# A change to a kernel

A Trainium2 kernel in Tile for eight cores. Each change is traced through the code before it is run; then its result is given, and at the end why.

## The inputs

From the reference program:

~~~python
D_MODEL = 2048
BATCH = 1
SEQ = 256
DEPTH = 1
GDN_HEADS = 8
GDN_DK = D_MODEL // 16
GDN_DV = D_MODEL // GDN_HEADS
GDN_QK = GDN_HEADS * GDN_DK
GDN_V = GDN_HEADS * GDN_DV
CONV_WIDTH = 4
RET_HEADS = 8
RET_DK = D_MODEL // 16
RET_DV = D_MODEL // RET_HEADS
RET_QK = RET_HEADS * RET_DK
RET_V = RET_HEADS * RET_DV
ROPE_BASE = 10000.0
CHUNK = 64
D_FF = ((8 * D_MODEL // 3 + 255) // 256) * 256
EPS = 1e-6
IN_SPLITS = (2 * GDN_QK + GDN_V, GDN_V, GDN_HEADS, GDN_HEADS,
             RET_QK, RET_QK, RET_V, RET_V, D_MODEL, D_MODEL)
N_IN = sum(IN_SPLITS)
kernel_name = "hybrid_gdn_retention_gated_merge"
_drawn_inputs = setup_float32
def setup_float32(seed: int = 0) -> dict:
    key = jax.random.key(0)
    ks = jax.random.split(key, 16)
    f32 = jnp.float32
    x = jax.random.normal(ks[0], (BATCH, SEQ, D_MODEL), f32)
    norm1_w = 1.0 + 0.02 * jax.random.normal(ks[1], (DEPTH, D_MODEL), f32)
    w_in = jax.random.normal(ks[2], (DEPTH, D_MODEL, N_IN), f32) * D_MODEL ** -0.5
    conv_w = jax.random.normal(ks[3], (DEPTH, CONV_WIDTH, 2 * GDN_QK + GDN_V), f32) * CONV_WIDTH ** -0.5
    a_log = jnp.log(jax.random.uniform(ks[4], (DEPTH, GDN_HEADS), f32, 1.0, 16.0))
    dt = jnp.exp(jax.random.uniform(ks[5], (DEPTH, GDN_HEADS), f32, float(np.log(1e-3)), float(np.log(1e-1))))
    dt_bias = dt + jnp.log(-jnp.expm1(-dt))
    gdn_norm_w = 1.0 + 0.02 * jax.random.normal(ks[6], (DEPTH, GDN_DV), f32)
    ret_norm_w = 1.0 + 0.02 * jax.random.normal(ks[7], (DEPTH, RET_V), f32)
    w_out = jax.random.normal(ks[8], (DEPTH, D_MODEL, D_MODEL), f32) * D_MODEL ** -0.5
    norm2_w = 1.0 + 0.02 * jax.random.normal(ks[9], (DEPTH, D_MODEL), f32)
    w_gate = jax.random.normal(ks[10], (DEPTH, D_MODEL, D_FF), f32) * D_MODEL ** -0.5
    w_up = jax.random.normal(ks[11], (DEPTH, D_MODEL, D_FF), f32) * D_MODEL ** -0.5
    w_down = jax.random.normal(ks[12], (DEPTH, D_FF, D_MODEL), f32) * D_FF ** -0.5
    norm_f_w = 1.0 + 0.02 * jax.random.normal(ks[13], (D_MODEL,), f32)
    return {"x": x, "norm1_w": norm1_w, "w_in": w_in, "conv_w": conv_w, "a_log": a_log,
            "dt_bias": dt_bias, "gdn_norm_w": gdn_norm_w, "ret_norm_w": ret_norm_w,
            "w_out": w_out, "norm2_w": norm2_w, "w_gate": w_gate, "w_up": w_up,
            "w_down": w_down, "norm_f_w": norm_f_w}
def setup_float32(seed=0):
    import zlib
    import numpy as np
    out = dict(_drawn_inputs(seed))
    spreads = {}
    factors = {'norm1_w': 3.097,
     'gdn_norm_w': 26.863,
     'ret_norm_w': 26.787,
     'norm2_w': 12.971,
     'norm_f_w': 7.703}
    for name, (base, spread) in spreads.items():
        noise = np.random.default_rng([zlib.crc32(name.encode()), seed]).standard_normal(out[name].shape)
        drawn = base * np.exp(spread * noise) if base else spread * noise
        out[name] = __import__('jax').numpy.asarray(drawn.astype(out[name].dtype))
    for name, factor in factors.items():
        out[name] = (out[name] * factor).astype(out[name].dtype)
    return out
def setup_inputs():
    return {k: jnp.asarray(v).astype(jnp.bfloat16) for k, v in setup_float32(0).items()}
~~~

## The kernel

This version passes the check below. Parts that the changes do not touch are left out, as marked.

~~~python
import heapq
from collections import deque
from contextlib import ExitStack, nullcontext
import numpy as np
import ml_dtypes
import concourse.bass as bass
import concourse.tile as tile
from concourse import mybir
BF = mybir.dt.bfloat16
F32 = mybir.dt.float32
A = mybir.AluOpType
AF = mybir.ActivationFunctionType
PE = mybir.EngineType.PE
CORES = ("core_a", "core_b", "hbm")
EPS = 1e-6
FLIGHT = 4
D = 2048
FF = 704
def input_shard_spec():
    col = (None, None, CORES)
    return {
        "w_out": col,
        "w_gate": col,
        "w_up": col,
        "w_down": col,
        "ret_norm_w": (None, CORES),
        "norm2_w": (None, CORES),
        "norm_f_w": (CORES,),
    }
# ... lines 30 to 52 left out
class Pacer:
    def __init__(self):
        self.t = 0.0
        self.jobs = deque()
        self.due = []
        self.n = 0
    def at(self, delay, fn):
        self.n += 1
        heapq.heappush(self.due, (self.t + delay, self.n, fn))
    def _due(self):
        while self.due and self.due[0][0] <= self.t:
            heapq.heappop(self.due)[2]()
    def add(self, *jobs):
        self.jobs.extend(jobs)
    def step(self):
        self._due()
        while self.jobs:
            try:
                self.t += next(self.jobs[0])
                return True
            except StopIteration:
                self.jobs.popleft()
                self._due()
        return False
    def fill(self, ns):
        end = self.t + ns
        while self.t < end and self.step():
            pass
    def until(self, cond):
        while not cond():
            if not self.step():
                if cond() or not self.due:
                    break
                t, _, fn = heapq.heappop(self.due)
                self.t = max(self.t, t)
                fn()
def kernel(tc: tile.TileContext, ins: dict, outs: list) -> None:
# ... lines 90 to 98 left out
    V, S_, P_, T = nc.vector, nc.scalar, nc.gpsimd, nc.tensor
    pace = Pacer()
# ... lines 101 to 109 left out
    ):
        mixall = [kp.tile([128, 8, 256], BF, name=f"mixall{t}") for t in range(2)]
        hall = [kp.tile([128, 8, 256], BF, name=f"hall{t}") for t in range(2)]
        hss = [kp.tile([128, 8, 2], BF, name=f"hss{t}") for t in range(2)]
        wab = kp.tile([128, 8, 32], BF, name="wab")
# ... lines 115 to 117 left out
        ) as cc:
            def gather(idx, dst, src, cc=cc, ns=3000):
                inc = cc.remote_dma_broadcast_einops(
                    dst[:], src, remote_sem=cc.sems[idx], repeat="R p f -> S p R f"
                )
                cc.wait_inc(cc.sems[idx], inc, acquire=[dst[:]], expected_ns=ns)
            rows1 = wk.tile([16, 128], BF, name="rows1")
            ident_t = wk.tile([128, 128], BF, name="ident")
# ... lines 126 to 128 left out
            xt = [wp.tile([128, D], BF, name=f"x{t}", offset=110592 + 4096 * t) for t in range(2)]
            sp_last = [None]
            def spq(dst, src):
                with tc.issue_after(sp_last[0].ins) if sp_last[0] else nullcontext():
                    sp_last[0] = nc.sync.dma_start(dst, src)
                return sp_last[0]
            def load_x(hf):
                for t in range(2):
                    (S_.dma_start if t > hf else spq)(
                        xt[t][:, hf * 1024 : (hf + 1) * 1024],
                        x[0, t * 128 : (t + 1) * 128, hf * 1024 : (hf + 1) * 1024],
                    )
            load_x(0)
            stream = []
            def bulk(dst, src, flight=4):
                d = spq(dst, src)
                if len(stream) >= flight:
                    tc.add_manual_dep(
                        d.ins,
                        stream[-flight].ins.name,
                        mybir.DependencyInfo(
                            mybir.DependencyClass.Sync, mybir.DependencyReason.DATA
                        ),
                        reason="bulk in flight",
                    )
                stream.append(d)
                return d
            pid = nc.partition_id()
            wc = wp.tile([128, 16, 768], BF, name="wc", offset=0)
            wt = wp.tile([128, 16, 1280], BF, name="wt", offset=24576)
            def load_in(dst, c0, off, n, ks=(0, 8), step=8):
                for k0 in ks:
                    bulk(
                        dst[:, k0 : k0 + step, c0 : c0 + n],
                        w_in[0, k0 * 128 : (k0 + step) * 128, bass.ds(off + pid * n, n)].rearrange(
                            "(k p) c -> p k c", p=128
                        ),
                    )
            load_in(wc, 256, 2048, 256, (0, 4), 4)
            wab_own = wk.tile([128, 2, 16], BF, name="wab_own")
# ... lines 169 to 172 left out
            alog_b = wk.tile([128, 2], BF, name="alog_b")
# ... lines 174 to 178 left out
            rows2 = wk.tile([4, 512], BF, name="rows2")
# ... lines 180 to 182 left out
            small = wk.tile([128, 256], BF, name="small")
# ... lines 184 to 187 left out
            rotab = wk.tile([128, 769], BF, name="rotab")
# ... lines 189 to 194 left out
            gw = wk.tile([128, 256], BF, name="gw")
            rw = wk.tile([128, 256], BF, name="rw")
            rows3 = wk.tile([2, 128], BF, name="rows3")
# ... lines 198 to 203 left out
            wo = wk.tile([128, 16, 256], BF, name="wo")
            for k0 in (0, 8):
                bulk(
                    wo[:, k0 : k0 + 8, :],
                    ins["w_out"][0, k0 * 128 : (k0 + 8) * 128, :].rearrange("(k p) c -> p k c", p=128),
                )
            warm = wp.tile([128, 512], BF, name="warm", offset=118784)
            V.memset(warm[:], 0.0)
            warm_ps = pd.tile([128, 512], F32, name="dps")
            for _ in range(6):
                T.matmul(warm_ps[:], warm[:, 0:128], warm[:], start=True, stop=True)
            cst = wk.tile([128, 4], F32, name="cst")
# ... lines 216 to 218 left out
            ones = wk.tile([128, 1], BF, name="ones")
# ... lines 220 to 222 left out
            def rsqrt(out_, in_, n):
                rk_i[0] = P_.tensor_tensor(out_, in_, cst[:, 0:n], A.pow)
            cols1 = wk.tile([128, 16], F32, name="cols1")
            uT = wp.tile([128, 16, 256], BF, name="uT", offset=118784)
            st = wk.tile([128, 12], F32, name="st")
            ms, rs1, hr1 = st[:, 4:6], st[:, 6:8], st[:, 8:10]
            def xhalf(hf, t):
                half = xt[t][:, hf * 1024 : (hf + 1) * 1024]
                sq = wp.tile([128, 1024], BF, name=f"sq{hf}{t}", offset=65536 + 2048 * (2 * hf + t))
                acc = st[:, 2 * hf + t : 2 * hf + t + 1]
                ts = slice(t * 128, (t + 1) * 128)
                nv = 8 if hf else 5
                tp = pm.tile([128, nv, 128], BF, name="pmt")
                ta = pd.tile([128, 8 - nv, 128], BF, name="dps") if nv < 8 else None
                if hf + t == 0:
                    rows_ps = pm.tile([128, 16], BF, name="pmt")
                    T.transpose(rows_ps[:], rows1[0:16, :], ident[0:16, 0:16])
                    V.tensor_copy(cols1[:], rows_ps[:])
                for kk in range(8):
                    o_ = tp[:, kk, :] if kk < nv else ta[:, kk - nv, :]
                    T.transpose(o_, half[:, kk * 128 : (kk + 1) * 128], ident)
                ev = V.tensor_tensor(
                    uT[:, hf * 8 : hf * 8 + nv, ts],
                    tp[:],
# ... lines 247 to 249 left out
                if hf == 0 and t:
                    with tc.issue_after(ev.ins):
                        V.tensor_tensor_reduce(sq[:], half, half, 1.0, 0.0, A.mult, A.add, acc)
                elif hf == 0:
# ... lines 254 to 262 left out
            def job_c(c0s, evacs):
                pss = [pd.tile([128, 256], F32, name="dps") for _ in c0s]
                for h4 in range(4):
                    for c0, ps in zip(c0s, pss):
                        for k in range(h4 * 4, h4 * 4 + 4):
                            T.matmul(
                                ps[:], wc[:, k, c0 : c0 + 128], uT[:, k, :], start=(k == 0), stop=(k == 15)
                            )
                            yield 131
                for ps, ev in zip(pss, evacs):
                    ev(ps)
            def job_t(t, c0, ev):
                ps = pd.tile([128, 256], F32, name="dps")
                for k in range(16):
                    T.matmul(
                        ps[:],
                        uT[:, k, t * 128 : (t + 1) * 128],
                        wt[:, k, c0 : c0 + 256],
                        start=(k == 0),
                        stop=(k == 15),
                    )
                    yield 131
                ev(ps)
            late = {}
            def ev_v(j):
                def f(ps):
                    late["v", j] = scaled(ps, last["ksT" if j else "kacc_i"])
                return f
            vjob = job_c([256, 384], [ev_v(0), ev_v(1)])
# ... lines 292 to 302 left out
            def pair_of(src, n, name):
                hl = wk.tile([128, 2 * n], BF, name=name)
                V.tensor_copy(hl[:, 0:n], src)
                last["pair"] = V.tensor_tensor(hl[:, n : 2 * n], src, hl[:, 0:n], A.subtract)
                return hl
            def spread(ps, hl, n, c, rhs):
                for i in range(2):
                    col = hl[:, i * n + c : i * n + c + 1]
                    T.matmul(ps, col.to_broadcast([128, 128]), rhs, start=(i == 0), stop=(i == 1))
            with tc.high_priority():
                rs1_hl = pair_of(rs1, 2, "rs1hl")
            xo = wk.tile([128, 2, 256], BF, name="xo")
            for t in range(2):
                P_.tensor_copy(xo[:, t, :], xt[t][:, bass.ds(pid * 256, 256)])
            rrow = wk.tile([128, 256], F32, name="rrow")
            cols = wk.tile([128, 16], F32, name="cols")
            ksT = wk.tile([128, 256], BF, name="ksT")
            qsT = wk.tile([128, 256], BF, name="qsT")
            vsT = wk.tile([128, 2, 256], BF, name="vsT")
            def scaled(ps, after=None):
                pp = rt.tile([128, 256], F32, name="pp", bufs=3)
                with tc.high_priority(), tc.issue_after(after.ins) if after else nullcontext():
                    V.tensor_tensor(pp[:], ps[:], rrow[:], A.mult)
                return pp
            def conv(pp, r0, after=None):
                acc = rt.tile([128, 256], F32, name="cacc", bufs=3)
                w3 = cols[:, r0 + 3 : r0 + 4]
                if r0 and not after:
                    S_.activation(acc[:], pp[:], AF.Copy, scale=w3)
                else:
                    with tc.issue_after(after.ins) if after else nullcontext():
                        V.tensor_scalar(acc[:], pp[:], w3, None, A.mult)
                for j in range(1, 4):
                    w = cols[:, r0 + 3 - j : r0 + 4 - j]
                    with tc.issue_after(last["ghl"].ins) if j == 2 and not r0 else nullcontext():
                        i = V.scalar_tensor_tensor(
                            acc[:, j:256], pp[:, 0 : 256 - j], w, acc[:, j:256], A.mult, A.add
# ... lines 340 to 343 left out
            def conv_silu(pp, r0, dst, after=None):
                acc = conv(pp, r0, after)
                with tc.issue_after(last["tab"].ins):
                    S_.activation(dst, acc[:], AF.Silu)
            def ev_k(ps):
                last["k_ps"] = ps
            def k_side(ps):
                rr_ps = pm.tile([128, 256], F32, name="pmt")
                for t in range(2):
                    spread(rr_ps[:, t * 128 : (t + 1) * 128], rs1_hl, 2, t, ident)
                with tc.high_priority():
                    last["rr"] = V.tensor_copy(rrow[:], rr_ps[:])
                    last["kpp"] = scaled(ps)
            def ev_q(ps):
                late["q"] = scaled(ps)
# ... lines 359 to 361 left out
            cv_ps = pm.tile([128, 16], BF, name="pmt")
# ... lines 363 to 366 left out
            ab_ps = pm.tile([128, 2, 16], F32, name="pmt")
            def ab_mm(t):
                for k in range(16):
                    T.matmul(
                        ab_ps[:, t, :],
                        uT[:, k, t * 128 : (t + 1) * 128],
                        wab[:, k // 2, (k % 2) * 16 : (k % 2 + 1) * 16],
                        start=(k == 0),
                        stop=(k == 15),
                    )
# ... lines 377 to 380 left out
            alog = wk.tile([128, 2], F32, name="alog")
            with tc.issue_after(last["sq"].ins):
                S_.copy(alog[:], alog_b[:])
            ab = wk.tile([128, 2, 2], F32, name="ab")
# ... lines 385 to 391 left out
            gs = wk.tile([128, 26], F32, name="gs")
# ... lines 393 to 412 left out
            th = wk.tile([128, 256], F32, name="th")
# ... lines 414 to 419 left out
            rot = [wk.tile([128, 256], BF, name=f"rot{s}") for s in range(2)]
            sc = wk.tile([128, 384], BF, name="sc")
            ready = set()
            pend = []
            def when(keys, fn):
                if all(k in ready for k in keys):
                    fn()
                else:
                    pend.append((keys, fn))
            at_t = {}
            def mark(key):
                ready.add(key)
                at_t[key] = pace.t
                for it in [p for p in pend if all(k in ready for k in p[0])]:
                    pend.remove(it)
                    it[1]()
            def ev_r(s):
                def f(ps):
                    raw = rt.tile([128, 256], BF, name="rraw", bufs=1)
                    hold = nullcontext() if s or "ZY" not in last else tc.issue_after(last["ZY"].ins)
                    with nullcontext() if s else tc.high_priority(), hold:
                        V.tensor_tensor(raw[:], ps[:], rrow[:], A.mult)
                    t1 = rt.tile([128, 256], BF, name="rt1", bufs=1)
                    P_.tensor_tensor(t1[:], raw[:], rotab[:, 0:256], A.mult)
                    t2 = rt.tile([128, 256], BF, name="rt2", bufs=2)
                    if s:
# ... lines 446 to 449 left out
                        V.tensor_tensor(rot[s][:], t1[:], t2[:], A.add)
                    else:
                        P_.tensor_tensor(t2[0:64, :], raw[64:128, :], rotab[64:128, 256:512], A.mult)
                        P_.tensor_tensor(t2[64:128, :], raw[0:64, :], rotab[0:64, 256:512], A.mult)
# ... lines 454 to 456 left out
                    if 0 in ready and 1 in ready:
                        pace.at(3900, scores)
                return f
            def scores():
                rq, rk_ = rot
                sc_ps = pm.tile([128, 384], F32, name="pmt")
                T.matmul(sc_ps[:, 0:256], rk_[:, 0:128], rq[:], start=True, stop=True)
                T.matmul(sc_ps[:, 256:384], rk_[:, 128:256], rq[:, 128:256], start=True, stop=True)
                V.tensor_tensor(sc[:, 0:256], sc_ps[:, 0:256], rotab[:, 512:768], A.mult)
                V.tensor_tensor(sc[:, 256:384], sc_ps[:, 256:384], rotab[:, 512:640], A.mult)
                ready.add("sc")
                for fn in waiting:
                    pace.at(2200, fn)
            waiting = []
            rv = [wk.tile([128, 256], BF, name=f"rv{t}") for t in range(2)]
            pb = [wk.tile([128, 256], BF, name=f"pb{t}") for t in range(2)]
            def ev_rv(t):
                def f(ps):
                    S_.activation(rv[t][:], ps[:], AF.Copy, scale=st[:, 6 + t : 7 + t])
                    if "sc" in ready:
                        pace.at(1500, lambda: ob(t))
                    elif t == 0:
                        waiting.append(lambda: ob(0))
                    else:
                        waiting.append(lambda: pace.at(5000, lambda: ob(1)))
                return f
            def ob(t):
                ob_ps = pm.tile([128, 256], F32, name="pmt")
                if t == 0:
                    T.matmul(ob_ps[:], sc[:, 0:128], rv[0][:], start=True, stop=True)
                else:
                    T.matmul(ob_ps[:], sc[:, 128:256], rv[0][:], start=True, stop=False)
                    T.matmul(ob_ps[:], sc[:, 256:384], rv[1][:], start=False, stop=True)
                with tc.high_priority() if t == 0 else nullcontext():
                    bst = rt.tile([128, 6], F32, name="bst")
                    V.bn_stats(bst[:], ob_ps[:])
                    mv = rt.tile([128, 4], F32, name="mv")
# ... lines 494 to 496 left out
                    obn = rt.tile([128, 256], BF, name="obn")
                    V.tensor_scalar(obn[:], ob_ps[:], mv[:, 0:1], mv[:, 3:4], A.subtract, A.mult)
                    V.scalar_tensor_tensor(pb[t][:], obn[:], 0.5, rw[:], A.mult, A.mult)
                mark(("pb", t))
            gt = [[wk.tile([128, 256], BF, name=f"gt{i}{t}") for i in range(4)] for t in range(2)]
            m1 = [wk.tile([128, 256], BF, name=f"m1{t}") for t in range(2)]
            def ev_g(t, i):
                def f(ps):
                    if i % 2 == 0:
                        S_.activation(gt[t][i][:], ps[:], AF.Silu, scale=st[:, 6 + t : 7 + t])
                    else:
                        S_.activation(gt[t][i][:], ps[:], AF.Tanh, scale=st[:, 8 + t : 9 + t])
                    if i == 1:
                        P_.tensor_tensor(m1[t][:], gt[t][0][:], gw[:], A.mult)
                        P_.tensor_tensor(gt[t][1][:], gt[t][1][:], m1[t][:], A.mult)
                        P_.tensor_tensor(m1[t][:], gt[t][1][:], m1[t][:], A.add)
                        mark(("m1", t))
                    if i == 3:
                        mx = rt.tile([128, 256], BF, name="mx")
                        def send():
                            mx_ps = pm.tile([128, 256], BF, name="pmt")
                            for j in range(2):
                                T.transpose(
                                    mx_ps[:, j * 128 : (j + 1) * 128], mx[:, j * 128 : (j + 1) * 128], ident
                                )
                            mxT = wk.tile([128, 256], BF, name=f"mxT{t}")
                            with tc.high_priority():
                                S_.copy(mxT[:], mx_ps[:])
                            gather(t, mixall[t], mxT[:])
                            pace.at((3400, 4400)[t], lambda: out_proj(t))
                        def mix():
                            with tc.high_priority():
                                V.scalar_tensor_tensor(
                                    gt[t][2][:], gt[t][3][:], 1.0, gt[t][2][:], A.add, A.mult
                                )
                                V.tensor_tensor(mx[:], gt[t][0][:], gt[t][2][:], A.add)
                            pace.at(max(at_t["ga", t] + 2300, at_t["pb", t] + 3100, pace.t + (1350, 1600)[t]) - pace.t, send)
                        when([("ga", t), ("sb", t)], mix)
                    if i == 2:
                        def gate_b():
                            with tc.high_priority() if t == 0 else nullcontext():
                                V.tensor_tensor(gt[t][2][:], gt[t][2][:], pb[t][:], A.mult)
                            mark(("sb", t))
                        when([("pb", t)], gate_b)
                return f
            h1 = [wk.tile([128, 2, 128], BF, name=f"h1_{t}") for t in range(2)]
            rs2 = [wk.tile([128, 128], F32, name=f"rs2_{t}") for t in range(2)]
            cols2 = wk.tile([128, 2], F32, name="cols2")
            xoT = wk.tile([128, 2, 256], BF, name="xoT")
            xc = wk.tile([128, 2, 256], F32, name="xc")
            def out_proj(t):
                ps = pd.tile([128, 2, 128], F32, name="dps")
# ... lines 549 to 558 left out
                hpay = wk.tile([128, 256], BF, name=f"hpay{t}")
                hsp = wk.tile([128, 2], BF, name=f"hsp{t}")
# ... lines 561 to 571 left out
                sq = rt.tile([128, 2, 128], BF, name="hsq")
                S_.activation(sq[:], h1[t][:], AF.Square)
                def send():
                    q_ps = pm.tile([128, 2], F32, name="pmt")
                    for j in range(2):
                        T.matmul(q_ps[:, j : j + 1], sq[:, j, :], ones[:], start=True, stop=True)
                    V.tensor_copy(hsp[:], q_ps[:])
                    gather(4 + t, hss[t], hsp[:])
                    ready.add(("hall", t))
                pace.at(1900, send)
            def rstd2(t):
                r2 = rt.tile([128, 4], F32, name="r2")
                V.reduce_sum(r2[:, 0:1], hss[t][:], axis=mybir.AxisListType.XY)
                V.tensor_scalar(r2[:, 1:2], r2[:, 0:1], 1.0 / D, EPS, A.mult, A.add)
                rsqrt(r2[:, 2:3], r2[:, 1:2], 1)
                hl = pair_of(r2[:, 2:3], 1, f"r2hl{t}")
                def f():
                    rp = pm.tile([128, 128], F32, name="pmt")
                    spread(rp[:], hl, 1, 0, ident)
                    V.tensor_copy(rs2[t][:], rp[:])
                return f
# ... lines 593 to 608 left out
            msl = wk.tile([128, 128], BF, name="msl")
            msl0 = wk.tile([128, 128], BF, name="msl0")
            muif = wk.tile([128, 128], BF, name="muif")
# ... lines 612 to 614 left out
            mk = {l: wk.tile([128, 256], BF, name=f"mk{l}") for l in (1, 2, 3)}
# ... lines 616 to 618 left out
            g_ps = pm.tile([128, 258], F32, name="pmt")
# ... lines 620 to 625 left out
            gsb = wk.tile([128, 3], F32, name="gsb")
            dd = wp.tile([128, 256], F32, name="dd", offset=110592)
            lexp = wp.tile([128, 256], BF, name="lexp", offset=110592 + 2048)
            eg, ek = gs[:, 8:10], gs[:, 10:11]
            egrow = wk.tile([128, 128], BF, name="egrow")
            lm = wk.tile([128, 2, 128], BF, name="lm")
            lm0 = wk.tile([128, 2, 128], BF, name="lm0")
            lmT = wk.tile([128, 2, 128], BF, name="lmT")
# ... lines 634 to 659 left out
            ss_ps = pm.tile([128, 2], F32, name="pmt")
            pace.fill(1500)
            kk_ps = pm.tile([128, 2, 128], F32, name="pmt")
# ... lines 663 to 665 left out
            with tc.high_priority():
                sqk = rt.tile([128, 256], BF, name="sqk")
# ... lines 668 to 673 left out
            attT = wk.tile([128, 2, 128], BF, name="attT")
            qgB = wk.tile([128, 128], BF, name="qgB")
            qe = wk.tile([128, 2], F32, name="qe")
            def lm_side():
                lt_ps = pm.tile([128, 2, 128], BF, name="pmt")
                for t in range(2):
                    T.transpose(lt_ps[:, t, :], lm[:, t, :], ident)
                V.tensor_tensor(lmT[:], lt_ps[:], ident.unsqueeze(1).to_broadcast([128, 2, 128]), A.add)
            def q_side():
                qk_ps = pm.tile([128, 2, 128], F32, name="pmt")
# ... lines 684 to 688 left out
                sqq = rt.tile([128, 256], BF, name="sqk")
                P_.tensor_tensor(sqq[:], qsT[:], qsT[:], A.mult)
                def norm():
                    qs_ps = pm.tile([128, 2], F32, name="pmt")
                    for t in range(2):
                        T.matmul(
                            qs_ps[:, t : t + 1], sqq[:, t * 128 : (t + 1) * 128], ones[:], start=True, stop=True
                        )
                    V.tensor_scalar(qe[:], qs_ps[:], EPS, 4.0 * 128.0 * EPS, A.add, A.mult)
                pace.at(2000, norm)
            kss, rk2, rk = gs[:, 12:14], gs[:, 14:16], gs[:, 16:18]
            nbr, br, cB = gs[:, 18:20], gs[:, 20:22], gs[:, 22:23]
            with tc.high_priority():
# ... lines 702 to 704 left out
                an = wk.tile([128, 2, 128], BF, name="an")
                P = wk.tile([128, 2, 128], BF, name="P")
# ... lines 707 to 722 left out
            wfb = wk.tile([128, 256], BF, name="wfb")
# ... lines 724 to 730 left out
            pace.fill(1500)
            pace.at(2500, lm_side)
            pt_ps = pm.tile([128, 2, 128], BF, name="pmt")
            for t in range(2):
                T.transpose(pt_ps[:, t, :], P[:, t, :], ident)
            PT = wk.tile([128, 2, 128], BF, name="PT")
# ... lines 737 to 739 left out
            ant = wk.tile([128, 2, 128], BF, name="ant")
            def ant_side():
                ant_ps = pm.tile([128, 2, 128], BF, name="pmt")
                for t in range(2):
                    T.transpose(ant_ps[:, t, :], an[:, t, :], ident)
                with tc.high_priority():
                    S_.copy(ant[:], ant_ps[:])
                for l in range(1, 4):
                    level(l, False)
                    level(l, True)
                cl[4] = an
            pace.at(1750, ant_side)
            def level(l, tr):
                c = wp.tile(
                    [128, 2, 128],
                    BF,
                    name=f"cl{int(tr)}{l}",
                    offset=(116224 if tr else 113664) + 512 * l,
                )
                P_.tensor_tensor(
                    c[:],
                    mk[l][:, 128 * tr : 128 * tr + 128].unsqueeze(1).to_broadcast([128, 2, 128]),
                    (ant if tr else an)[:],
                    A.mult,
                )
                (clt if tr else cl)[l] = c
            identb = ident.unsqueeze(1).to_broadcast([128, 2, 128])
            def mm2(ps, o, lhs, rhs):
                for t in range(2):
                    T.matmul(ps[:, o + t, :], lhs[:, t, :], rhs[:, t, :], start=True, stop=True)
                pace.t += 130
            def pair():
                return (
                    pg.tile([128, 4, 128], F32, name="gX"),
                    pg.tile([128, 4, 128], F32, name="gY"),
                )
            kSc = wk.tile([128, 128], BF, name="kSc")
            bv = [wk.tile([128, 256], BF, name=f"bv{t}") for t in range(2)]
            def v_side(t):
                v_ps = pm.tile([128, 256], BF, name="pmt")
                for j in range(2):
                    T.transpose(
                        v_ps[:, j * 128 : (j + 1) * 128], vsT[:, j, t * 128 : (t + 1) * 128], ident
                    )
                S_.activation(bv[t][:], v_ps[:], AF.Copy, scale=br[:, t : t + 1])
                if t:
                    return
                kt_ps = pm.tile([128, 128], BF, name="pmt")
                T.transpose(kt_ps[:], ksT[:, 0:128], ident)
                S_.activation(kSc[:], kt_ps[:], AF.Copy, scale=ek)
            def conv_q():
                conv_silu(late["q"], 4, qsT[:])
                pace.at(3500, q_side)
            def conv_v(j):
                conv_silu(late["v", j], 8 + 4 * j, vsT[:, j, :], None if j else last["an"])
                if j:
                    pace.at(3700, lambda: v_side(0))
                    pace.at(5200, lambda: v_side(1))
            convs = [lambda: conv_v(1), conv_q, lambda: None]
            pace.fill(500)
# ... lines 800 to 802 left out
            with tc.high_priority():
                P2 = wk.tile([128, 2, 128], BF, name="P2")
                P2T = wk.tile([128, 2, 128], BF, name="P2T")
                V.tensor_copy(P2[:], gx[:, 0:2, :])
                S_.copy(P2T[:], gy[:, 0:2, :])
                X = rt.tile([128, 2, 128], BF, name="X")
                Y = rt.tile([128, 2, 128], BF, name="Y")
# ... lines 810 to 818 left out
            with tc.high_priority():
                P4 = wk.tile([128, 2, 128], BF, name="P4")
                P4T = wk.tile([128, 2, 128], BF, name="P4T")
                X2 = rt.tile([128, 2, 128], BF, name="X")
                Y2 = rt.tile([128, 2, 128], BF, name="Y")
                S_.copy(P4[:], gx[:, 0:2, :])
                S_.copy(P4T[:], gy[:, 0:2, :])
                V.tensor_tensor(Y2[:], gy[:, 2:4, :], Y[:], A.add)
                V_x4 = V.tensor_tensor(X2[:], gx[:, 2:4, :], X[:], A.add)
                last["X4"] = V_x4
                X, Y = X2, Y2
            pace.fill(1300)
            with tc.high_priority():
                gx, gy = pair()
                mm2(gx, 0, P4T, X)
                mm2(gy, 0, P4, Y)
                X2 = rt.tile([128, 2, 128], BF, name="X")
                Y2 = rt.tile([128, 2, 128], BF, name="Y")
                V.tensor_tensor(Y2[:], gy[:, 0:2, :], Y[:], A.add)
                V.tensor_tensor(X2[:], gx[:, 0:2, :], X[:], A.add)
                X, Y = X2, Y2
            for l in range(1, 5):
                pace.fill(800)
                if l == 4:
                    break
                with tc.high_priority():
                    gx, gy = pair()
                    ZY = rt.tile([128, 2, 128], BF, name="ZY")
                    mm2(gy, 0, cl[l], Y)
                    last["ZY"] = V.tensor_copy(ZY[:], gy[:, 0:2, :])
                    ZX = rt.tile([128, 2, 128], BF, name="ZX")
                    mm2(gx, 0, clt[l], X)
                    S_.copy(ZX[:], gx[:, 0:2, :])
                pace.fill(800)
                with tc.high_priority():
                    gx, gy = pair()
                    mm2(gy, 0, X, ZY)
                    Y2 = rt.tile([128, 2, 128], BF, name="Y")
                    V.tensor_tensor(Y2[:], gy[:, 0:2, :], Y[:], A.add)
                    mm2(gx, 0, Y, ZX)
                    X2 = rt.tile([128, 2, 128], BF, name="X")
                    V.tensor_tensor(X2[:], gx[:, 0:2, :], X[:], A.add)
                    X, Y = X2, Y2
                convs[l - 1]()
            with tc.high_priority():
                gx, gy = pair()
                ZY = rt.tile([64, 2, 64], BF, name="Z4", bufs=1)
                for t in range(2):
                    T.matmul(
                        gy[0:64, t, 0:64], cl[4][64:128, t, 0:64], Y[64:128, t, 64:128], start=True, stop=True
                    )
                V.tensor_copy(ZY[:], gy[0:64, 0:2, 0:64])
            pace.t += 65
            pace.fill(800)
            with tc.high_priority():
                gx, gy = pair()
                for t in range(2):
                    T.matmul(gy[0:64, t, 0:64], X[0:64, t, 0:64], ZY[:, t, :], start=True, stop=True)
                V.tensor_copy(Y[0:64, :, 64:128], gy[0:64, 0:2, 0:64])
            pace.t += 65
            pace.fill(1000)
            gx, gy = pair()
            o_pss = [g[:, 0:2, :].rearrange("p a b -> p (a b)") for g in (gx, gy)]
            u_ps = pm.tile([128, 256], F32, name="pmt")
            T.matmul(u_ps[:], Y[:, 0, :], bv[0][:], start=True, stop=True)
            uA = wk.tile([128, 256], BF, name="uA")
            with tc.high_priority():
                S_.copy(uA[:], u_ps[:])
            ra = wk.tile([128, 4], F32, name="ra")
            def oa_post(t, o_ps):
                junk = rt.tile([128, 256], BF, name="junk", bufs=1)
                S_.activation(junk[:], o_ps, AF.Square, scale=1.0 / 8, accum_out=ra[:, t : t + 1])
                with tc.high_priority():
                    V.tensor_tensor(ra[:, t : t + 1], ra[:, t : t + 1], qe[:, t : t + 1], A.add)
                    rsqrt(ra[:, 2 + t : 3 + t], ra[:, t : t + 1], 1)
                def gate():
                    with tc.high_priority(), tc.issue_after(last["rB"].ins):
                        V.scalar_tensor_tensor(
                            gt[t][0][:], o_ps, ra[:, 2 + t : 3 + t], m1[t][:], A.mult, A.mult
                        )
                    mark(("ga", t))
                when([("m1", t), ("rB", t)], gate)
            mark(("rB", 1))
            pace.fill(1200)
            T.matmul(o_pss[0], attT[:, 0, :], uA[:], start=True, stop=True)
            s_ps = pm.tile([128, 256], F32, name="pmt")
            T.matmul(s_ps[:], kSc[:], uA[:], start=True, stop=True)
            oa_post(0, o_pss[0])
            St = wk.tile([128, 256], BF, name="S")
            with tc.high_priority():
                S_.copy(St[:], s_ps[:])
            pace.fill(800)
            ks_ps = pm.tile([128, 256], F32, name="pmt")
            T.matmul(ks_ps[:], ksT[:, 128:256], St[:], start=True, stop=True)
            rB = wk.tile([128, 256], BF, name="rB")
            held = tc.issue_after(last["eps", 0].ins) if ("eps", 0) in last else nullcontext()
            with tc.high_priority(), held:
                last["rB"] = V.scalar_tensor_tensor(rB[:], ks_ps[:], cB, bv[1][:], A.mult, A.add)
            mark(("rB", 0))
            pace.fill(1000)
            ub_ps = pm.tile([128, 256], F32, name="pmt")
            T.matmul(ub_ps[:], Y[:, 1, :], rB[:], start=True, stop=True)
            uB = wk.tile([128, 256], BF, name="uB")
            with tc.high_priority():
                S_.copy(uB[:], ub_ps[:])
            pace.fill(800)
            T.matmul(o_pss[1], qgB[:], St[:], start=True, stop=False)
            T.matmul(o_pss[1], attT[:, 1, :], uB[:], start=False, stop=True)
            oa_post(1, o_pss[1])
            wgu = wp.tile([128, 16, 2, FF], BF, name="wgu", offset=65536)
            w5 = wp.tile([128, 16, 128], BF, name="w5", offset=110592)
            for lo, hi, step in ((0, 384, 2), (384, 704, 4)):
                for i, nm in enumerate(("w_gate", "w_up")):
                    for k0 in range(0, 16, step):
                        bulk(
                            wgu[:, k0 : k0 + step, i, lo:hi],
                            ins[nm][0, k0 * 128 : (k0 + step) * 128, lo:hi].rearrange(
                                "(k p) c -> p k c", p=128
                            ),
                        )
            wd = wp.tile([128, 8, 5, 256], BF, name="wd", offset=0)
            wdp = wp.tile([128, 4, 256], BF, name="wdp", offset=20480)
            def load_wd():
                wdv = ins["w_down"][0].rearrange("(r f) c -> r f c", r=8)
                for r in range(8):
                    bulk(wd[:, r, 0:3, :], wdv[r, 0:384, :].rearrange("(m p) c -> p m c", p=128), 4)
                    bulk(wd[:, r, 3:5, :], wdv[r, 448:704, :].rearrange("(m p) c -> p m c", p=128), 4)
                wdo = wdv[:, 384:448, :].rearrange("(j two) f c -> two f j c", two=2)
                for o in range(2):
                    bulk(wdp[64 * o : 64 * o + 64, :, :], wdo[o], 4)
                bulk(wfb[:], ins["norm_f_w"][:].rearrange("(o c) -> o c", o=1).to_broadcast([128, 256]), 4)
            def own_cols():
                xo_ps = pm.tile([128, 2, 256], BF, name="pmt")
                for t in range(2):
                    for j in range(2):
                        T.transpose(
                            xo_ps[:, j, t * 128 : (t + 1) * 128], xo[:, t, j * 128 : (j + 1) * 128], ident
                        )
                V.tensor_copy(xoT[:], xo_ps[:])
                c2_ps = pm.tile([128, 2], BF, name="pmt")
                T.transpose(c2_ps[:], rows3[:], ident[0:2, 0:2])
                V.tensor_copy(cols2[:], c2_ps[:])
                for j in range(2):
                    S_.activation(xc[:, j, :], xoT[:, j, :], AF.Copy, scale=cols2[:, j : j + 1])
            pace.at(2500, own_cols)
            pace.until(lambda: not pace.jobs)
            load_wd()
            apay = [wp.tile([128, 6, 128], BF, name=f"apay{t}", offset=118784 + 1536 * t) for t in range(2)]
            fpt = [wp.tile([128, 256], BF, name=f"fp{t}", offset=121856 + 512 * t) for t in range(2)]
            half = wk.tile([128, 1], F32, name="half")
            with tc.issue_after(last["eps", 0].ins):
                V.tensor_copy(half[:], rotab[:, 768:769])
            def job_pair(t, m0, m1):
                jobs = [job_gu(t, m0), job_gu(t, m1)]
                for _ in range(2):
                    for j in jobs:
                        for _ in range(16):
                            yield next(j)
                for j in jobs:
                    for c in j:
                        yield c
            def job_gu(t, m):
                n = 2 if m < 5 else 1
                ps = pd.tile([128, n, 128], F32, name="dps")
                for s in range(n):
                    for k in range(16):
                        c0 = (0, 128, 256, 448, 576)[m] if m < 5 else 0
                        T.matmul(
                            ps[:, s, :],
                            wgu[:, k, s, c0 : c0 + 128] if m < 5 else w5[:, k, :],
                            hall[t][:, k // 2, (k % 2) * 128 : (k % 2 + 1) * 128],
                            start=(k == 0),
                            stop=(k == 15),
                        )
                        yield 66
                def ev():
                    rsb = rs2[t][:].unsqueeze(1).to_broadcast([128, n, 128])
                    gu = rt.tile([128, n, 128], BF, name=f"gu{n}")
                    V.tensor_tensor(gu[:], ps[:], rsb, A.mult)
                    sg = rt.tile([128, 128], BF, name="sg")
                    if n == 2:
                        last["sg"] = S_.activation(sg[:], gu[:, 0, :], AF.Silu)
                        gu_i = V.tensor_tensor(apay[t][:, m, :], sg[:], gu[:, 1, :], A.mult)
                        if (t, m) == (0, 2):
                            with tc.issue_after(gu_i.ins):
                                V.tensor_copy(
                                    w5[:].rearrange("p k (s c) -> p k s c", s=2), wgu[:, :, :, 384:448]
                                )
                    else:
                        u2 = rt.tile([128, 128], BF, name="u2", bufs=1)
                        V.tensor_copy(u2[0:64, :], gu[64:128, 0, :])
                        for o, up in ((64, gu[64:128, 0, :]), (0, u2[0:64, :])):
                            S_.activation(sg[o : o + 64, :], gu[0:64, 0, :], AF.Silu)
                            V.scalar_tensor_tensor(
                                apay[t][o : o + 64, 5, :],
                                sg[o : o + 64, :],
                                half[o : o + 64, :],
                                up,
                                A.mult,
                                A.mult,
                            )
                    mark(("gu", t, m))
                def ev0():
                    rs_mm[t]()
                    ev()
                if m == 0:
                    pace.at(1900, ev0)
                else:
                    ev()
                mark(("gu", t, m))
            rs_mm = {}
            if ("hall", 0) not in ready:
                pace.until(lambda: ("hall", 0) in ready)
            rs_mm[0] = rstd2(0)
            early = (0, 1, 2, 3)
            pace.add(*[job_gu(0, m) for m in early[:3]], job_pair(0, 3, 4))
            pace.until(lambda: ("hall", 1) in ready)
            rs_mm[1] = rstd2(1)
        aall = [wp.tile([128, 2, 8, 384], BF, name=f"aall{t}", offset=24576 + 12288 * t) for t in range(2)]
        fall = [wp.tile([128, 8, 256], BF, name=f"fall{t}", offset=49152 + 4096 * t) for t in range(2)]
        fsa = [wk.tile([128, 8, 2], F32, name=f"fsa{t}") for t in range(2)]
        with tc.collective(
            replica_groups=[list(range(8))], shared_outs=[s[:] for s in aall + fall + fsa], sems=10
        ) as cc2:
            def gather_a(i):
                t, h = divmod(i, 2)
                dst = aall[t][:, h]
                inc = cc2.remote_dma_broadcast_einops(
                    dst,
                    apay[t][:, 3 * h : 3 * h + 3, :].rearrange("p m t -> p (m t)"),
                    remote_sem=cc2.sems[i],
                    repeat="R p f -> S p R f",
                )
                cc2.wait_inc(cc2.sems[i], inc, acquire=[dst], expected_ns=4000)
            pace.add(job_gu(0, 5))
            pace.add(*[job_gu(1, m) for m in early])
            pace.add(job_gu(1, 5), job_gu(1, 4))
            when([("gu", 0, m) for m in (0, 1, 2)], lambda: gather_a(0))
            when([("gu", 1, m) for m in (0, 1, 2)], lambda: gather_a(2))
            when([("gu", 0, m) for m in (3, 4, 5)], lambda: gather_a(1))
            pace.until(lambda: not pace.jobs)
            gather_a(3)
            epsc = wk.tile([128, 1], F32, name="epsc")
            V.memset(epsc[:], EPS)
            with tc.issue_after(last["sg"].ins):
                S_.preload_act_table(AF.Sqrt)
            fss = [wk.tile([128, 2], F32, name=f"fs{t}") for t in range(2)]
            rf = [wk.tile([128, 3], F32, name=f"rf{t}") for t in range(2)]
            def gather_s(t):
                inc = cc2.remote_dma_broadcast_einops(
                    fsa[t][:], fss[t][:], remote_sem=cc2.sems[8 + t], repeat="R p f -> S p R f"
                )
                cc2.wait_inc(cc2.sems[8 + t], inc, acquire=[fsa[t][:]], expected_ns=2000)
            cut = (0, 192, 256)
            def gather_y(t, j):
                dst = fall[t][:, :, cut[j] : cut[j + 1]]
                inc = cc2.remote_dma_broadcast_einops(
                    dst,
                    fpt[t][:, cut[j] : cut[j + 1]],
                    remote_sem=cc2.sems[4 + 2 * t + j],
                    repeat="R p f -> S p R f",
                )
                cc2.wait_inc(cc2.sems[4 + 2 * t + j], inc, acquire=[dst], expected_ns=3000)
            def down(t):
                am = wp.tile([128, 4, 128], BF, name=f"am{t}", offset=123008 + 1024 * t)
                ao = aall[t][:, 1, :, 256:384].rearrange("p (j two) f -> p j two f", two=2)
                V.tensor_tensor(am[:], ao[:, :, 0, :], ao[:, :, 1, :], A.add)
                def half_y(j):
                    cs = slice(cut[j], cut[j + 1])
                    y = pd.tile([128, cut[j + 1] - cut[j]], F32, name="dps")
                    tiles = [(r, m) for m in range(3) for r in range(8)]
                    tiles += [(r, m) for m in (3, 4) for r in range(8)]
                    if t == 0:
                        tiles = [(r, m) for r in range(8) for m in range(5)]
                    for i, (r, m) in enumerate(tiles):
                        h, mm = divmod(m, 3)
                        T.matmul(
                            y[:],
                            aall[t][:, h, r, mm * 128 : (mm + 1) * 128],
                            wd[:, r, m, cs],
                            start=(i == 0),
                            stop=False,
                        )
                    for i in range(4):
                        T.matmul(y[:], am[:, i, :], wdp[:, i, cs], start=False, stop=False)
                    for b in range(2):
                        lo, hi = max(cut[j], 128 * b), min(cut[j + 1], 128 * b + 128)
                        if lo < hi:
                            T.matmul(
                                y[:, lo - cut[j] : hi - cut[j]],
                                h1[t][:, b, :],
                                ident[:, lo - 128 * b : hi - 128 * b],
                                start=False,
                                stop=hi == cut[j + 1],
                            )
                    js = rt.tile([128, 256], BF, name="junk", bufs=1)
                    S_.activation(js[:, 0 : cut[j + 1] - cut[j]], y[:], AF.Square, accum_out=fss[t][:, j : j + 1])
                    V.tensor_tensor(fpt[t][:, cs], y[:], wfb[:, cs], A.mult)
                    if j:
                        gather_s(t)
                    gather_y(t, j)
                return half_y
            def final(t):
                fs = rf[t]
                V.reduce_sum(fs[:, 0:1], fsa[t][:], axis=mybir.AxisListType.XY)
                S_.activation(fs[:, 1:2], fs[:, 0:1], AF.Sqrt, scale=1.0 / D, bias=epsc[:])
                V.reciprocal(fs[:, 2:3], fs[:, 1:2])
                fin = wp.tile([128, 8, 256], BF, name=f"fin{t}", offset=110592 + 4096 * t)
                ov = out[0, t * 128 : (t + 1) * 128, :].rearrange("p (r c) -> p r c", r=8)
                for q, lo, hi in ((nc.sync, 0, 2), (S_, 2, 4), (nc.sync, 4, 8)):
                    V.tensor_scalar(fin[:, lo:hi, :], fall[t][:, lo:hi, :], fs[:, 2:3], None, A.mult)
                    q.dma_start(ov[:, lo:hi, :], fin[:, lo:hi, :])
            with tc.manual_schedule(
                engines={mybir.EngineType.DVE, mybir.EngineType.Activation, mybir.EngineType.Pool}
            ):
                d0 = down(0)
                d0(0)
                d0(1)
                d1 = down(1)
                final(0)
                d1(0)
                d1(1)
                final(1)
~~~

## The check

Each version is built for the chip and then run in the instruction-level simulator with its race detector on. The run must end, and the outputs must be finite and agree with the reference within bounds. A version can fail by a data race, a semaphore race, a deadlock, NaN or inf, wrong values, a read of memory that it has not written, or a refusal by the build. The simulator fills memory that was never written with NaN and refuses most reads of bytes that still belong to an earlier tile. Tile gives a tile its slot at its first write; tiles of one tag take their slots in the order in which the code first writes them, while other ready work may be reordered; a deadlock over slots is found when the kernel is built.

## Change 1, to the kernel above

~~~diff
--- before.py
+++ after.py
@@ -941,11 +941,11 @@
             def load_wd():
                 wdv = ins["w_down"][0].rearrange("(r f) c -> r f c", r=8)
                 for r in range(8):
-                    bulk(wd[:, r, 0:3, :], wdv[r, 0:384, :].rearrange("(m p) c -> p m c", p=128), 4)
-                    bulk(wd[:, r, 3:5, :], wdv[r, 448:704, :].rearrange("(m p) c -> p m c", p=128), 4)
+                    bulk(wd[:, r, 0:3, :], wdv[r, 0:384, :].rearrange("(m p) c -> p m c", p=128), 10)
+                    bulk(wd[:, r, 3:5, :], wdv[r, 448:704, :].rearrange("(m p) c -> p m c", p=128), 10)
                 wdo = wdv[:, 384:448, :].rearrange("(j two) f c -> two f j c", two=2)
                 for o in range(2):
-                    bulk(wdp[64 * o : 64 * o + 64, :, :], wdo[o], 4)
+                    bulk(wdp[64 * o : 64 * o + 64, :, :], wdo[o], 10)
                 bulk(wfb[:], ins["norm_f_w"][:].rearrange("(o c) -> o c", o=1).to_broadcast([128, 256]), 4)
             def own_cols():
                 xo_ps = pm.tile([128, 2, 256], BF, name="pmt")
@@ -1021,17 +1021,18 @@
                 def ev0():
                     rs_mm[t]()
                     ev()
+                    mark(("rs", t))
                 if m == 0:
-                    pace.at(1900, ev0)
+                    pace.at(1900 if t else 900, ev0)
                 else:
-                    ev()
+                    when([("rs", t)], ev)
                 mark(("gu", t, m))
             rs_mm = {}
             if ("hall", 0) not in ready:
                 pace.until(lambda: ("hall", 0) in ready)
             rs_mm[0] = rstd2(0)
             early = (0, 1, 2, 3)
-            pace.add(*[job_gu(0, m) for m in early[:3]], job_pair(0, 3, 4))
+            pace.add(job_pair(0, 0, 1), job_gu(0, 2), job_pair(0, 3, 4))
             pace.until(lambda: ("hall", 1) in ready)
             rs_mm[1] = rstd2(1)
         aall = [wp.tile([128, 2, 8, 384], BF, name=f"aall{t}", offset=24576 + 12288 * t) for t in range(2)]
~~~

### Trace

1. The diff, hunk by hunk.
   - `load_wd`: the `bulk` flight rises from 4 to 10 for 16 `wd` loads and 2 `wdp` loads. `wfb` keeps 4. Buffers are `wd` (offset 0), `wdp` (offset 20480) and `wfb`, on the sync queue.
   - `ev0`: adds `mark(("rs", t))` after `ev()`.
   - The end of `job_gu`: the delay for m = 0 becomes 900 when t = 0 and stays 1900 when t = 1. Other m go through `when([("rs", t)], ev)`. It touches PSUM tag `dps`, `rs2[t]` and `apay[t]`.
   - Job list for t = 0: `job_pair(0, 0, 1), job_gu(0, 2), job_pair(0, 3, 4)` replaces three single jobs and the pair.

2. Flight 10. `bulk` adds a Sync dependency on `stream[-flight]` before it appends. The 64 `wgu` loads alone come earlier: 16 for the columns from 0 to 384 (8 per weight), then 8 more (4 per weight), times the printed loops. Corrected count: step 2 gives 8 chunks for each of 2 weights, which is 16, and step 4 gives 4 for each, which is 8, so there are 24 loads. With the `wc` and `wo` bulks the stream exceeds 10 well before `wd`, so `stream[-10]` exists.
   - First `wd` load: depends on the tenth load back, a `wgu` load.
   - Middle, r = 4: depends on the load five r's back in pairs, a `wgu` or `wd` load.
   - Last `wdp` load: depends on a `wd` load ten back.
   Every edge points backwards.

3. Does the old limit of 4 protect any bytes? `wd` spans 8*5*256*2 = 20480 bytes from 0 and `wdp` 2048 bytes from 20480, so both end at 22528, inside the old `wc` (16*768*2 = 24576). The two new tiles are disjoint. Reuse of `wc` bytes is ordered by the tile release against its matmul readers, and a flight count names only earlier loads, never those matmuls. The readers in `down` consume `wd` and `wdp` as tiles, so they wait for the loads that wrote them.

4. Can ten loads share completion semaphores unsafely? The Trainium skill's DMA page warns that two DMAs in flight on one semaphore can let a wait pass early. The kernel names no semaphore for these loads. The increments and waits are generated for each dependency, and the sync edge of `bulk` was only an extra throttle. Printed code already issues `spq` loads with no throttle (`load_x`). Nothing printed ties lane reuse to a flight of 4, though lane assignment itself is not printed, so a small doubt remains here.

5. The new pair for t = 0, by hand. `job_pair` makes generators for m = 0 and 1, each with n = 2, hence 32 yields of 66. The order is 16 of m = 0, 16 of m = 1, 16 of m = 0, 16 of m = 1, 4224 in all. No `next(j)` meets StopIteration, since 32 yields are available. Then m = 0 resumes and ends: `pace.at(900, ev0)`, then the key ("gu", 0, 0) is marked. Then m = 1 ends: ("rs", 0) is absent, so `ev` goes to `pend`, and ("gu", 0, 1) is marked before its `apay` is written.

6. Can `gather_a(0)` be written ahead of the m = 1 evacuation, sending unwritten `apay[0][:, 1, :]`? It needs ("gu", 0, 2). Job m = 2 takes 32 steps, 2112. Each `step` calls `_due` first, so at about 14 steps `ev0` runs: `rs_mm[0]()`, `ev` of m = 0, then `mark(("rs", 0))`, which runs `ev` of m = 1. At the end of m = 2, `when` finds the key and evacuates at once. So slots 0, 1 and 2 of `apay[0]` are all written in program order before the gather, even if the gather is registered earlier through `pend` or later with its keys already ready. This holds because 900 < 2112.

7. t = 1: m = 0 ends, then `ev0` is due at +1900, and m = 1 needs 2112. `ev0` therefore runs before m = 1 ends, ("rs", 1) is present, and every later `ev` is immediate. `rs_mm[1]` is assigned before those jobs are added. `gather_a(3)` follows `until(lambda: not pace.jobs)`, after 1/5 and 1/4 have evacuated. `gather_a(1)` needs 3, 4 and 5 of t = 0, all evacuated immediately because ("rs", 0) was marked.

8. Does nested `mark` break `pend`? The outer `mark(("rs", 0))` snapshots its list, removes the entry and calls `ev`, which calls `mark(("gu", 0, 1))`. If two entries waited on ("rs", 0), the inner call would take the second, and the outer `pend.remove(it)` would raise. For t = 0 only m = 1 waits; m = 2 ends 1212 after `ev0`. For t = 1 none waits. A nested call could also run a gather, but ("gu", 0, 2) is not ready at that point. The list has one entry, so removal is single.

9. PSUM slots. Before, `ps` of m = 0 was open while m = 1 accumulated: two live `dps` tiles. Now m = 0 and m = 1 stay live until `ev0`, while m = 2 begins a third. Each tile is 2*128*4 = 1024 bytes, within one bank, and the two groups of one tile sit in disjoint columns, the second starting after the first is finished, so clearing bits does no harm. Separate tiles sit in separate banks, so the interleaving in the pair is safe as well.

10. Could the third tile deadlock? The buffer count of `pd` is not printed. If it were 2, the first matmul of m = 2 would wait for the release of m = 0 by the `V.tensor_tensor(gu[:], ps[:], rsb, A.mult)` in `ev0`. That needs `rs2[0]`, made by `spread` into a `pmt` tile from `hl`, which needs `hss[0]`. None of this reads m = 2's tile. The `spread` matmuls are written after 14 of m = 2's matmuls, so with PE kept in written order they stand behind a matmul still waiting for its slot. So with only two slots the result would be a cycle, not a stall.

11. Another case is `out_proj(1)` taking a `dps` tile while m = 0 and 1 hold theirs, with its `q_ps` (`pmt`) written before `rp`. `send` comes at least 1900 after `out_proj(1)`, and `rp` 900 after the pair ends, so this order is possible if `out_proj(1)` falls early in the 4224 of the pair. With only two `dps` slots, `q_ps` would wait for that tile, that tile for m = 0, and m = 0 for `rp` behind `q_ps`: a cycle. With three slots it does not close. The `pd` line and part of `out_proj` are left out, so the cycle cannot be shown; it remains the main risk.

12. `rs2[0]` for the earlier `ev0`: `rstd2(0)` is called before the jobs are added, so `hl` is written before `spread` reads it, and `rs2[0]` is written in `rs_mm` before any `ev` reads it. m = 1 now evacuates after `ev0` by the key. The `w5` copy still follows `gu_i` of (0, 2) and precedes job (0, 5) in the code. Here the delay of 900 changes placement and leaves these reads behind their writes.

13. Weighing. No certain fault is found. The riskiest new access is the gather of `apay[0]` after the premature ("gu", 0, 1) mark, closed by `when([("rs", t)], ev)` together with 900 < 2112. The remaining risks are a slot cycle on `dps` and unprinted semaphore lanes under ten loads. The forecast is a pass.

Verdict before the run: it passes the check (chance of passing: 79 in 100).

### Result

The version passed the check.

## Why change 1 passed

A near version read memory that it had not written, or went out of bounds:

~~~text
concourse.bass_interp.WorkerFailure: Worker process crashed during simulation: 1 (exit code 1), 2 (exit code 1), 3 (exit code 1), 4 (exit code 1), 5 (exit code 1), 6 (exit code 1), 7 (exit code 1), 8 (exit code 1)
Worker 1 raised RuntimeError: Attempt to read data for sbuf tensor rs2_0_417 (id: 71) accessed memory that's uninitialized
(The other workers' errors are in this exception's `raised`, and on stderr.)
~~~

From that version to this one:

~~~diff
--- before.py
+++ after.py
@@ -1022,8 +1022,9 @@
                     rs_mm[t]()
                     ev()
+                    mark(("rs", t))
                 if m == 0:
-                    pace.at(1900, ev0)
+                    pace.at(1900 if t else 900, ev0)
                 else:
-                    ev()
+                    when([("rs", t)], ev)
                 mark(("gu", t, m))
             rs_mm = {}
~~~

The easiest place to break is `rs2[0]`. In `job_pair(0, 0, 1)` both generators use up their 32 yields in the alternating loops. The tail then finishes m = 0 and m = 1 with no pace time between them. m = 0 only schedules `ev0`, and `ev0` calls `rs_mm[0]()`, whose `V.tensor_copy(rs2[t][:], rp[:])` is the write of `rs2[0]`. An immediate `ev()` for m = 1 would therefore trace `V.tensor_tensor(gu[:], ps[:], rsb, A.mult)` ahead of that write. Shortening the delay to 900 cannot help, since zero time passes.

`when([("rs", t)], ev)` keeps it right. It parks m = 1 until `mark(("rs", t))`, which stands after `rs_mm[t]()` in `ev0`. The near version had a plain `ev()` there, and its message names `rs2_0_417` as uninitialized; the message names only the tensor, but in the printed code only `ev` reads `rs2[t]`, and m = 1's is the only one for t = 0 that the near version traces before `ev0`.

The deciding rule, that never-written memory may as a rule not be read, comes from the check and the message; the order comes from the code. The former single jobs were protected by time: 1900 is below the 2112 that m = 1 takes. For t = 1 the same times still hold, but the key now guards `rs2[1]` as well.

The trace in hindsight. Steps 5 and 12 decided it: m = 1 parks on the absent key, and `rs2[0]` is written "in `rs_mm` before any `ev` reads it". Step 13 ranked the gather of `apay[0]` as riskiest, while the near run broke on `rs2[0]`.

False: step 2, "The 64 `wgu` loads", corrected there to 24; also its r = 4 "a `wgu` or `wd` load", since ten back from loads 8 and 9 is always `wgu`. Step 8, "1212 after `ev0`": steps of 66 put `ev0` at 924, so 1188. Step 3, "both end at 22528": `wd` ends at 20480 and only `wdp` ends at 22528; both still lie inside the old `wc`.

Steps 10 and 11 rested on the unprinted `pd` count, and step 4 on unprinted lane assignment. The pass settles for this build that no slot cycle and no detected race arose; the chip was not run.

To carry over. When jobs are interleaved so that they end together, check that every evacuation is traced after the delayed callback that writes its shared operand; a delay that sufficed for sequential jobs may no longer separate them.
